# A change to a kernel

A Trainium2 kernel in Tile. Each change is traced through the code before it is run; then its result is given, and at the end why.

## The inputs

From the reference program:

~~~python
D_MODEL = 1024
BATCH = 1
SEQ = 1024
DEPTH = 1
GM_WIDTH = D_MODEL
GM_GROUPS = 8
GM_GROUP_DIM = GM_WIDTH // GM_GROUPS
GM_CHUNK = 128
SSM_D_INNER = 2 * D_MODEL
SSM_HEAD_DIM = 64
SSM_HEADS = SSM_D_INNER // SSM_HEAD_DIM
SSM_GROUPS = 8
SSM_HEADS_PER_GROUP = SSM_HEADS // SSM_GROUPS
SSM_STATE = 128
SSM_CONV = 4
SSM_CHUNK = 128
SSM_CONV_DIM = SSM_D_INNER + 2 * SSM_GROUPS * SSM_STATE
N_BRANCH = 2
SPLITS = (
    GM_WIDTH,
    2 * GM_WIDTH,
    3 * GM_WIDTH,
    3 * GM_WIDTH + SSM_D_INNER,
    3 * GM_WIDTH + SSM_D_INNER + SSM_CONV_DIM,
    3 * GM_WIDTH + SSM_D_INNER + SSM_CONV_DIM + SSM_HEADS,
    3 * GM_WIDTH + SSM_D_INNER + SSM_CONV_DIM + SSM_HEADS + D_MODEL,
)
N_IN = 3 * GM_WIDTH + SSM_D_INNER + SSM_CONV_DIM + SSM_HEADS + N_BRANCH * D_MODEL
EPS = 1e-6
kernel_name = "hybrid_gmlp_ssd_gated_merge"
_drawn_inputs = setup_inputs
def setup_inputs(seed: int = 0) -> dict:
    key = jax.random.key(seed)
    ks = jax.random.split(key, 24)
    nrm = jax.random.normal
    L, D = DEPTH, D_MODEL
    dt0 = jnp.exp(jax.random.uniform(ks[10], (L, SSM_HEADS), minval=np.log(1e-3), maxval=np.log(1e-1)))
    return {
        "x": nrm(ks[0], (BATCH, SEQ, D), jnp.float32),
        "c": nrm(ks[1], (BATCH, D), jnp.float32),
        "ada_w": nrm(ks[2], (L, D, 3 * D), jnp.float32) * D ** -0.5,
        "ada_b": 0.01 * nrm(ks[3], (L, 3 * D), jnp.float32),
        "norm_w": 1.0 + 0.1 * nrm(ks[4], (L, D), jnp.float32),
        "w_in": nrm(ks[5], (L, D, N_IN), jnp.float32) * D ** -0.5,
        "gm_ln_w": 1.0 + 0.1 * nrm(ks[6], (L, GM_WIDTH), jnp.float32),
        "gm_ln_b": 0.01 * nrm(ks[7], (L, GM_WIDTH), jnp.float32),
        "gm_ws": nrm(ks[8], (L, GM_GROUPS, GM_CHUNK, GM_CHUNK), jnp.float32) * GM_CHUNK ** -0.5,
        "gm_bs": 1.0 + 0.1 * nrm(ks[9], (L, GM_GROUPS, GM_CHUNK), jnp.float32),
        "conv_w": nrm(ks[11], (L, SSM_CONV, SSM_CONV_DIM), jnp.float32) * SSM_CONV ** -0.5,
        "conv_b": 0.01 * nrm(ks[12], (L, SSM_CONV_DIM), jnp.float32),
        "dt_bias": dt0 + jnp.log(-jnp.expm1(-dt0)),
        "a_log": jnp.log(jax.random.uniform(ks[13], (L, SSM_HEADS), minval=1.0, maxval=16.0)),
        "d_skip": 1.0 + 0.1 * nrm(ks[14], (L, SSM_HEADS), jnp.float32),
        "ssm_norm_w": 1.0 + 0.1 * nrm(ks[15], (L, SSM_D_INNER), jnp.float32),
        "w_proj_a": nrm(ks[16], (L, GM_WIDTH, D), jnp.float32) * GM_WIDTH ** -0.5,
        "w_proj_b": nrm(ks[17], (L, SSM_D_INNER, D), jnp.float32) * SSM_D_INNER ** -0.5,
        "w_out": nrm(ks[18], (L, D, D), jnp.float32) * D ** -0.5,
        "final_norm_w": 1.0 + 0.1 * nrm(ks[19], (D,), jnp.float32),
    }
def setup_inputs(seed=0):
    import zlib
    import numpy as np
    out = dict(_drawn_inputs(seed))
    spreads = {}
    factors = {'ada_b': 5.493,
     'gm_ln_w': 3.422,
     'gm_ln_b': 39.527,
     'conv_b': 24.003,
     'd_skip': 20.294,
     'gm_bs': 2.72}
    for name, (base, spread) in spreads.items():
        noise = np.random.default_rng([zlib.crc32(name.encode()), seed]).standard_normal(out[name].shape)
        drawn = base * np.exp(spread * noise) if base else spread * noise
        out[name] = __import__('jax').numpy.asarray(drawn.astype(out[name].dtype))
    for name, factor in factors.items():
        out[name] = (out[name] * factor).astype(out[name].dtype)
    return out
~~~

## The kernel

This version passes the check below. Parts that the changes do not touch are left out, as marked.

~~~python
from contextlib import ExitStack
import concourse.bass as bass
import concourse.tile as tile
from concourse import mybir
from concourse._compat import with_exitstack
from concourse.masks import make_identity
F32 = mybir.dt.float32
F32R = mybir.dt.float32r
I32 = mybir.dt.int32
AF = mybir.ActivationFunctionType
ALU = mybir.AluOpType
PSUM = bass.MemoryType.PSUM
DRAM = bass.MemoryType.DRAM
P = 128
D = 1024
S = 1024
KT = D // P
NCH = S // P
NG = 8
HPG = 4
NH = 32
HD = 64
EPS = 1e-6
# ... lines 24 to 26 left out
COL_DT = 9216
# ... lines 28 to 35 left out
):
    nc = tc.nc
    V, A, G, PE = nc.vector, nc.scalar, nc.gpsimd, nc.tensor
    ctx.enter_context(nc.allow_non_contiguous_dma(reason="small parameter vectors"))
    x, out = x[0], out[0]
    ada_w, w_in, gm_ws, gm_bs = ada_w[0], w_in[0], gm_ws[0], gm_bs[0]
# ... lines 42 to 62 left out
    pin = tc.keep_in_program_order
    def mm(acc, l, r, first=True, last=True):
        pin(PE.matmul(acc, l, r, start=first, stop=last))
# ... lines 66 to 69 left out
    def load(dst, src):
        pin(nc.sync.dma_start(dst, src))
    def store(dst, src):
        nc.scalar.dma_start(dst, src)
    ident = cst([P, P], "ident")
    make_identity(nc, ident)
    ones = cst([P, P], "ones")
    G.memset(ones, 1.0)
    tri = cst([P, P], "tri")
    G.affine_select(out=tri, in_=ones, compare_op=ALU.is_ge, fill=0.0, base=0,
                    pattern=[[1, P]], channel_multiplier=-1)
    nhalf = cst([P, NCH], "nhalf")
    V.memset(nhalf, -0.5)
    def rsqrt(dst, v, tmp):
        V.tensor_scalar(dst.bitcast(I32), v.bitcast(I32), -0.5, float(0x5F3759DF),
                        op0=ALU.mult, op1=ALU.add)
        for _ in range(3):
            V.tensor_mul(tmp, dst, dst)
            V.scalar_tensor_tensor(tmp, tmp, -0.5, v, op0=ALU.mult, op1=ALU.mult)
            V.scalar_tensor_tensor(dst, tmp, 1.5, dst, op0=ALU.add, op1=ALU.mult)
# ... lines 90 to 92 left out
    dtb = cst([P, NH], "dtb")
    abc = cst([P, NH], "abc")
    dskt = edg([P, 16], "dskt")
    dsk = cst([P, NH], "dsk")
    sc = edg([P, KT], "sc")
    dthq = cst([P, NCH * NH], "dthq")
    dde = cst([P, NCH * NH], "dde")
    nacs = cst([P, NCH * NH], "nacs")
    cd = cst([P, NCH * NH], "cd")
    ssq = cst([P, NG * NCH + 24], "ssq")
# ... lines 103 to 109 left out
    BN = ("b11", "t1", "t2", "b22", "t3", "b21", "t4")
    bop = {}
    for nm in BN:
        bop[nm] = [[hp.tile([P, 512], F32R, name=f"{nm}{v}{k}", tag=f"{nm}{v}{k}") for k in range(4)] for v in "hl"]
    KS = (0, 4, 1, 5, 2, 6, 3, 7)
    W0 = 256
    NB0 = 2
    ps0 = tc.tile_pool(name="ps0", bufs=1, space=PSUM)
    psum0 = ps0.__enter__()
    def ax(name, tag="pm"):
        return psum0.tile([P, 512], F32, name=name, tag=tag, bufs=2 if tag == "px" else 1)
    hfs = {}
    def last_split(nm):
        hi, lo, t = bop[nm][0][3], bop[nm][1][3], hfs[{"t1": (3, 0), "t2": (7, 1), "t3": (3, 1), "t4": (7, 0)}[nm]]
        pin(A.copy(hi, t))
        pin(V.tensor_sub(lo, t, f32(hi)))
# ... lines 126 to 130 left out
    with tc.tile_pool(name="p0", bufs=1, reuse_waits="tile") as p0:
        pxs = {(0, 0): ax("px0_0", "px")}
        pp = ax("pp")
        pd = ax("pd", "pd")
        accw = [psum0.tile([P, 1024], F32, name=f"acc{i}", tag=f"acc{i}") for i in range(NB0)]
        accs = [[t[:, 0:512], t[:, 512:1024]] for t in accw]
        xt = [p0.tile([P, D], F32, name=f"x{t}", tag=f"x{t}") for t in range(NCH)]
        aw, wk = {}, {}
        pms, mds, hhs = {}, {}, {}
        def aw_tile(n):
            return p0.tile([P, KT, 2, P], F32, name=f"aw{n}", tag="aw", bufs=2)
# ... lines 142 to 150 left out
        scz = p0.tile([P, KT, 32], F32, name="scz", tag="scz")
        V.memset(scz, 0.0)
        pkb = p0.tile([P, 2, P], F32, name="pkb", tag="pkb")
        V.memset(pkb[:, 0], 0.0)
        at = 0
        for src, n in [(c, 8), (norm_w, 8), (ada_b, 24)]:
            load(pk[at : at + n, :], src[0].rearrange("(r q) -> r q", q=P))
            at += n
        def load_aw(n):
            k = KS[n]
            if n:
                aw[n] = aw_tile(n)
            for j in range(2):
                load(aw[n][:, :, j, :],
                     ada_w[:, j * D + k * P : j * D + (k + 1) * P].rearrange("(k p) c -> p k c", p=P))
        def load_w0(n):
            k = KS[n]
            raw = p0.tile([P, W0], F32, name=f"w0r{n}", tag="w0r", bufs=2)
            hi = p0.tile([P, W0], F32R, name=f"w0h{n}", tag="w0h", bufs=2)
            lo = p0.tile([P, W0], F32R, name=f"w0l{n}", tag="w0l", bufs=2)
            load(raw, w_in[k * P : (k + 1) * P, COL_GA : COL_GA + W0])
            wk[n] = (raw, hi, lo)
        def split_w0(n):
            raw, hi, lo = wk[n]
            pin(A.copy(hi, raw))
            pin(V.tensor_sub(lo, raw, f32(hi)))
        def load_x(ts):
            for t in ts:
                load(xt[t], x[t * P : (t + 1) * P, :])
        load_x(range(4))
        load_aw(0)
        load_w0(0)
        load_x(range(4, NCH))
# ... lines 184 to 198 stand in the diff
        pin(V.tensor_scalar_add(par[:, 24:32], par[:, 24:32], 1.0))
        pin(A.activation(sc, par[:, 0:8], AF.Tanh, scale=0.5))
        pin(V.scalar_tensor_tensor(sc, sc, 1.0, par[:, 0:8], op0=ALU.add, op1=ALU.mult))
        pin(V.tensor_scalar_mul(sc, sc, 0.5))
        pin(V.tensor_copy(scz[:, :, 0:1], sc.unsqueeze(2)))
        def matvec(n):
            pms[n] = pm = ax(f"pm{n}")
            for i in range(KT):
                q = i % 4
# ... lines 208 to 214 stand in the diff
            for j in range(2):
                mm(pm[:, 256 + j : 257 + j], row[:, j * P : (j + 1) * P], ones[:, 0:1])
            md = p0.tile([P, 2], F32, name=f"md{n}", tag="md", bufs=3)
            pin(V.tensor_add(md[:, 0:1], pm[:, 256:257], par[:, 16 + k : 17 + k]))
            pin(V.scalar_tensor_tensor(md[:, 1:2], pm[:, 257:258], par[:, 24 + k : 25 + k], par[:, 8 + k : 9 + k],
                                       op0=ALU.add, op1=ALU.mult))
            mds[n] = md
        def transposes(n, h):
            k = KS[n]
            px = pxs[n, h] if n + h == 0 else ax(f"px{n}_{h}", "px")
            for i in range(4):
                tp(px[:, i * P : (i + 1) * P], xt[4 * h + i][:, k * P : (k + 1) * P], ident)
            pxs[n, h] = px
        def rows_of_h(n, h):
            k, md, px = KS[n], mds[n], pxs[n, h]
            if k < 4 and h:
                b12 = wide(f"b12_{k}", F32R)
                hh, hl = b12[:, 0:512], b12[:, 512:1024]
            else:
                nm = ("b11" if k < 4 else ("b21", "b22")[h])
                hh, hl = bop[nm][0][k % 4], bop[nm][1][k % 4]
            if n + h:
                hfs[k, h] = hf_tile(k, h)
            hf = hfs[k, h]
            if n + h:
                for t in (hh, hf):
                    pin(A.activation(t, px, AF.Identity, scale=md[:, 1:2], bias=md[:, 0:1]))
            else:
                pin(V.tensor_scalar(hf, px, md[:, 1:2], md[:, 0:1], op0=ALU.mult, op1=ALU.add))
                pin(V.tensor_copy(hh, hf))
            pin(V.tensor_sub(hl, hf, f32(hh)))
            hhs[n, h] = (hh, hl)
        def t_split(nm, k, t):
            hi, lo = bop[nm][0][k], bop[nm][1][k]
            A.copy(hi, t)
            V.tensor_sub(lo, t, f32(hi))
        def t_first(k):
# ... lines 252 to 254 left out
        def t_second(k):
# ... lines 256 to 258 left out
        def t_third(k):
            b21, b22 = hfs[k + 4, 0], hfs[k + 4, 1]
            V.tensor_sub(b21, b21, b22)
# ... lines 262 to 265 left out
        def last_sums(step):
            b11, b12, b21, b22 = hfs[3, 0], hfs[3, 1], hfs.get((7, 0)), hfs.get((7, 1))
            if step == 0:
                V.tensor_sub(b11, b12, b11)
            elif step == 1:
# ... lines 271 to 273 left out
            else:
                pin(V.tensor_sub(b21, b21, b22))
        def first_products(n):
            raw, wh, wl = wk[n]
            for h in halves(n):
                hh, hl = hhs[n, h]
                for lw, r in ((wh, hh), (wl, hh), (wh, hl)):
                    for i, c0 in enumerate((0, P)):
                        mm(accs[i][h], lw[:, c0 : c0 + P], r, n == 0 and lw is wh and r is hh,
                           n == KT - 1 and r is hl)
                        yield
        def dt_products(k):
# ... lines 286 to 299 stand in the diff
            part = xt[t][:, half * 512 : (half + 1) * 512]
            if eng is A:
# ... lines 302 to 341 stand in the diff
            for i in range(2):
                tp(pp[:, i * P : (i + 1) * P], pkb[:, i], ident)
            for i in range(2):
                pin(V.tensor_copy((par2, cwt)[i], pp[:, i * P : (i + 1) * P]))
# ... lines 346 to 361 stand in the diff
                    load_aw(n + 2)
                    load_w0(n + 2)
                if at == 1 and n == 1:
                    load(dtb, dt_bias.to_broadcast([P, NH]))
                    load(abc, a_log.to_broadcast([P, NH]))
                    load(dsk, d_skip.to_broadcast([P, NH]))
                if at in todo:
# ... lines 369 to 377 stand in the diff
    wspool = tc.tile_pool(name="wspool", bufs=1, reuse_waits="tile")
    wsp = wspool.__enter__()
    gmpool = tc.tile_pool(name="gmpool", bufs=1, side="right", reuse_waits="tile")
    gm = gmpool.__enter__()
    gxpool = tc.tile_pool(name="gxpool", bufs=1, side="right", reuse_waits="tile")
    gx = gxpool.__enter__()
    def first_gate(i):
        sg = wide(f"sg{i}")
        for h in range(2):
            A.activation(sg[:, h * 512 : (h + 1) * 512], accs[i][h], AF.Tanh, scale=0.5)
        later(2 + i, store, th_d[i * P : (i + 1) * P, :], sg)
    def first_dt():
        dtt = wide("dtt")[:, 0:512]
        pin(V.tensor_copy(dtt, pd))
        later(2, store, dt_d, dtt)
# ... lines 393 to 399 left out
    slot = [0]
    def later(delay, f, *a):
        tasks.append((slot[0] + delay, f, a))
# ... lines 403 to 408 left out
    def wt(name, tag, bufs, dt=F32R):
        return (wsp if tag == "ws" else wp).tile([P, 512], dt, name=name, tag=tag, bufs=bufs)
    def pair_weights(name, c1, c2):
        a = {}
        for nm, col, k0 in (("11", c1, 0), ("21", c2, 0), ("22", c2, 4), ("12", c1, 4)):
            a[nm] = t = wt(f"a{nm}{name}", "ws", 8, F32)
            load(t.rearrange("p (k c) -> p k c", k=4),
                 w_in[k0 * P : (k0 + 4) * P, col : col + P].rearrange("(k p) c -> p k c", p=P))
        s1, s2, s4 = (wt(f"s{i}{name}", "ws", 8, F32) for i in (1, 2, 4))
        s3 = a["21"]
        parts = {"p1": a["11"], "p5": s1, "p6": s2, "p3": s4, "p2": a["12"], "p7": s3, "p4": a["22"]}
        ops = {}
        def parts_of(*nms):
            for nm in nms:
                if nm not in ops:
                    ops[nm] = wt(f"{nm}{name}h", "wh", 8), wt(f"{nm}{name}l", "wl", 8)
                (hi, lo), t = ops[nm], parts[nm]
                A.copy(hi, t)
                V.tensor_sub(lo, t, f32(hi))
# ... lines 428 to 431 left out
        parts_of("p1", "p5", "p6", "p3", "p2", "p7", "p4")
        return ops
    def product(ps, l, bn, first=True):
        (lh, ll), (rh, rl) = l, bop[bn]
        for n, (lw, r) in enumerate(((lh, rh), (lh, rl), (ll, rh))):
            for k in range(4):
                pin(PE.matmul(ps, lw[:, k * P : (k + 1) * P], r[k], start=first and n + k == 0,
# ... lines 439 to 441 left out
    def pair(name, ops, done1, done2, after=None, whole=False):
        keep = pin if name in first_c1 and not p2r else lambda i: i
        after = after or (lambda n: None)
# ... lines 445 to 447 left out
        def p2():
            pz = bank(f"z{name}")
            product(pz, ops["p2"], "b21")
            out(V.tensor_add, c1[:, 0:512], c1[:, 0:512], pz)
        px = psum.tile([P, 512], F32, name=f"x{name}", tag="px", bufs=2)
        product(px, ops["p1"], "b11")
        c1 = first_c1.pop(name) if name in first_c1 else wide(f"c1{name}")
        out(A.copy, c1[:, 0:512], px)
        after(0)
        py = bank(f"y{name}")
# ... lines 458 to 460 left out
        out(A.copy, p5, py)
# ... lines 462 to 465 left out
        out(A.copy, c1[:, 512:1024], px)
# ... lines 467 to 470 left out
        if not whole:
# ... lines 472 to 478 left out
        else:
            out(A.copy, c2[:, 512:1024], px)
            V.tensor_add(c2[:, 512:1024], c2[:, 512:1024], p5)
        after(4 if whole else 5)
        if whole:
            p2()
            done1(c1)
        def p4():
            product(px, ops["p4"], "t4", False)
            out(A.copy, c2[:, 0:512], px)
# ... lines 489 to 520 left out
        A.activation(e, e, AF.Exp, scale=-1.0)
# ... lines 522 to 539 left out
        V.scalar_tensor_tensor(pl, pl, 1.0, e, op0=ALU.add, op1=ALU.mult)
        V.tensor_scalar(dtr, dtr, 0.0, 0.5, op0=ALU.max, op1=ALU.mult)
# ... lines 542 to 573 left out
        G.affine_select(out=wsn, in_=wsn, compare_op=ALU.is_ge, fill=0.0, base=0,
                        pattern=[[0, NG], [-1, P]], channel_multiplier=1)
# ... lines 576 to 657 left out
    def wb_quarter(i):
        wb_parts(i, "wba", 4, 1, wbr[i][:, 2:3])
        later(1, wb_sums, i)
    def wb_sums(i):
        raw = wbr.pop(i)
        a11, a12, a22, a21 = (raw[:, n] for n in range(4))
# ... lines 664 to 669 left out
    def v_block():
        V_OPS = (("p1", "b11", "x"), ("p5", "t1", "y"), ("p6", "t2", "x"), ("p3", "b22", "y"), ("p7", "t3", "x"),
# ... lines 672 to 685 left out
        def operands(u):
# ... lines 687 to 701 left out
            hi, lo = wt(f"{nm}v{k}h", "wh", 8), wt(f"{nm}v{k}l", "wl", 8)
# ... lines 703 to 707 left out
        live, loaded = [0], [0]
# ... lines 709 to 720 left out
        ps = {"x": [psum.tile([P, 512], F32, name=f"vx{j}", tag="px", bufs=2) for j in range(2)]}
# ... lines 722 to 725 left out
        def part(nm, j):
            return res[nm][j // 2][:, j % 2 * 512 : (j % 2 + 1) * 512]
        def finished(nm, i):
            rows, c = (0, 4)[nm[2] == "2"] + 2 * i, (0, 1)[nm[1] == "2"]
# ... lines 730 to 750 left out
        for u, (nm, k) in enumerate(units):
            _, bn, pn = V_OPS[u // 4]
            if u == 4:
                ps["y"] = [bank(f"vy{j}") for j in range(4)]
            at = [(u, n, j) for j in range(4) for n in range(3)]
            if u == 0:
                ends = [(0, 2, 0), (0, 2, 1)] + [(0, n, j) for j in (2, 3) for n in range(3)]
                at = [(i, n, j) for i in range(2) for n in range(2) for j in range(2)] + ends
            elif u == 1:
                at = [(1, 2, 0), (1, 2, 1)] + [(1, n, j) for j in (2, 3) for n in range(3)]
# ... lines 761 to 790 left out
    def mix_load(g):
        vns[g] = vn = wide(f"vm{g}")
        load(vn, v_d[g])
        for ch in range(NCH):
            cs = slice(ch * P, (ch + 1) * P)
            A.activation(vn[:, cs], vn[:, cs], AF.Identity, scale=vr[:, 1, ch : ch + 1], bias=vr[:, 2, ch : ch + 1])
    def mix(g):
# ... lines 798 to 800 left out
        for q in range(2):
            pm = bank(f"mix{g}_{q}")
# ... lines 803 to 862 left out
        for _ in range(1 if len(convs) in (1, 4, 7) else 2):
# ... lines 864 to 869 left out
    class Group:
# ... lines 871 to 960 left out
        def evacuate(self, s, yi, yn):
# ... lines 962 to 966 left out
            y1 = turn(y1_r, f"y1{nm}", F32).rearrange("p (j t) -> p j t", j=2)
# ... lines 968 to 988 left out
        def squares(self, yz, sq):
            for j in range(2):
                A.activation(sq[j], yz[:, j], AF.Square)
            G.tensor_add(sq[0], sq[0], sq[1])
        def post2(self, q, sq):
# ... lines 994 to 1001 left out
            if q == 1:
                c8 = slice(g * NCH, (g + 1) * NCH)
                G.tensor_tensor(ssq[:, c8], ssq[:, c8], nhalf, op=ALU.pow)
                if g < NG - 2:
                    later(8, self.post3)
        def post3(self):
            g = self.g
            pr = rows_bank[0](f"pr{g}")
            tp(pr[0:NCH, 0:P], ssq[:, g * NCH : (g + 1) * NCH], ident)
            row = (cwt, tri)[g % 2][0:NCH, :]
            V.tensor_copy(row, pr[0:NCH, 0:P])
            store(rs_d[g].rearrange("o (c p) -> (o c) p", p=P), row)
    groups = [Group(g) for g in range(NG)]
    rows_bank = [bank]
    order = [(2 * r + j, s) for r in range(NG // 2) for s in range(4) for j in range(2)]
    done_f, done_d = [0], [0]
    def fetch(n):
        while done_f[0] < min(n, len(order)):
            g, s = order[done_f[0]]
            groups[g].fetch(s)
            done_f[0] += 1
    def decays(n):
        while done_d[0] < min(n, len(order)):
            g, s = order[done_d[0]]
            groups[g].decay(s)
            done_d[0] += 1
    def start_ssd():
        fetch(2)
        for n in range(2):
            later(3 + 5 * n, decays, n + 1)
            g, s = order[n]
            later(13 + n, groups[g].prep, s)
# ... lines 1034 to 1036 left out
    later(216, dt_part1)
    later(30, mix_weights)
    for i in range(4):
        later(78 + (138 - 78) // 3 * i, gate_part, [2 * i, 2 * i + 1])
# ... lines 1041 to 1044 left out
    def ring(n):
        return [room.pop(0) for _ in range(n)], [0]
    def turn(r, name, dt=F32R):
        tags, at = r
        at[0] += 1
        return take(name, tags[(at[0] - 1) % len(tags)], dt)
    def ya_load(k):
        ya_tags[k] = tags = [room.pop(0) for _ in range(4)]
        yh, yl = ([take(f"y{v}{k}{i}", tags[2 * n + i]) for i in range(2)] for n, v in enumerate("hl"))
        for i in range(2):
            load(f32(yl[i]), ya_d[k][:, i * 512 : (i + 1) * 512])
        ya_raw[k] = yh, yl
    def ya_operand(k):
        yh, yl = ya_raw[k]
        for i in range(2):
            pin(A.copy(yh[i], f32(yl[i])))
# ... lines 1061 to 1063 left out
    def wa_load(dd):
        war[dd] = []
        for i in range(2):
            wr = turn(war_r[0], f"wa{dd}_{i}", F32)
            load(wr.rearrange("p (k c) -> p k c", k=4),
                 w_proj_a[i * 512 : (i + 1) * 512, dd * P : (dd + 1) * P].rearrange("(k p) c -> p k c", p=P))
            war[dd].append(wr)
    def wa_block(dd):
        was[dd] = []
        for i, wr in enumerate(war.pop(dd)):
            wh, wl = turn(wah_r[0], f"wah{dd}_{i}"), turn(wal_r[0], f"wal{dd}_{i}")
            A.copy(wh, wr)
            V.tensor_sub(wl, wr, f32(wh))
            was[dd].append((wh, wl))
    def beside(n):
# ... lines 1079 to 1081 left out
        elif n == 1:
# ... lines 1083 to 1085 left out
            more = [room.pop(0) for _ in range(2)]
            room.extend(more)
        elif n < 5:
# ... lines 1089 to 1097 left out
    held = []
# ... lines 1099 to 1108 left out
    for n, (name, _, _, d1, d2, g) in enumerate(todo):
        if n == 0:
            later(5, stats)
        if n == NPRE:
            gxpool.__exit__(None, None, None)
            prepool = tc.tile_pool(name="prepool", bufs=1, side="right", reuse_waits="tile")
            pre = prepool.__enter__()
            wb_load(0)
# ... lines 1117 to 1123 stand in the diff
            prepool.__exit__(None, None, None)
            gmpool.__exit__(None, None, None)
            w4pool.__exit__(None, None, None)
            p2rpool = tc.tile_pool(name="p2r", bufs=1, side="right", reuse_waits="tile")
            p2r = p2rpool.__enter__()
            w4[:] = [p2r, 4]
            first_c1[name] = wide(f"c1{name}")
# ... lines 1131 to 1137 left out
        if g is not None:
            later(1 if g else 3, mix, g)
            if g + 1 < NG:
                later(7, mix_load, g + 1)
# ... lines 1142 to 1149 left out
    def proj_a():
        for dd in range(KT):
            if dd + 2 < KT:
                wa_load(dd + 2)
            ths, pms = [], []
            for h in range(2):
                th = turn(tha_r, f"tha{dd}_{h}", F32)
                load(th, th_d[dd * P : (dd + 1) * P, h * 512 : (h + 1) * 512])
                ths.append(th)
                pms.append(bank(f"pma{dd}_{h}"))
            for k in range(KT):
                wh, wl = was[dd][k // 4]
                yh, yl = yas[k]
                ks = slice(k % 4 * P, (k % 4 + 1) * P)
                for n, (lw, r) in enumerate(((wh, yh), (wh, yl), (wl, yh))):
                    for h in range(2):
                        mm(pms[h], lw[:, ks], r[h], k + n == 0, k == KT - 1 and n == 2)
                    yield
                if k == 1 and dd + 1 < KT:
                    wa_block(dd + 1)
            keep = pin if dd == KT - 1 else lambda i: i
            for h in range(2):
                keep(V.scalar_tensor_tensor(ths[h], ths[h], 1.0, pms[h], op0=ALU.add, op1=ALU.mult))
            for h in range(2):
                keep(nc.scalar.dma_start(mt_d[dd][:, h * 512 : (h + 1) * 512], ths[h]))
    for r in (war_r, wah_r, wal_r):
        r[0][0].extend(room.pop(0) for _ in range(2))
# ... lines 1177 to 1191 left out
    left = [3 * KT * KT]
    def draw(n):
        for _ in range(n):
            left[0] -= next(fill, 1) is None
# ... lines 1196 to 1199 left out
    def step(n, *fs):
        for f in fs:
            item(getattr(groups[order[n][0]], f), order[n][1])
# ... lines 1203 to 1221 left out
    room.extend(tag for k in range(KT - 2) for tag in ya_tags[k])
# ... lines 1223 to 1263 left out
        nm, k = units[u]
        if nm in fresh:
# ... lines 1266 to 1268 left out
        if nm in WB:
            load(f32(t), wb_d[k][:, WB[nm]])
        else:
            raws[u] = raw = gate_slot(f"{nm}r{k}") if nm == "p1" else slot_tile(f"{nm}r{k}")
            n = k if nm == "p1" else KT + k
            load(raw, w_proj_b[n * P : (n + 1) * P, 0:512])
    def operands(u):
        nm, k = units[u]
        if nm in fresh:
# ... lines 1278 to 1280 left out
        b21, b22 = yt.get((KT + k, 0)), yt.get((KT + k, 1))
# ... lines 1282 to 1287 left out
        hi, lo = turn(bh_r, f"{nm}bh{k}"), turn(bl_r, f"{nm}bl{k}")
# ... lines 1289 to 1292 left out
        if nm not in WB:
# ... lines 1294 to 1304 left out
        elif nm == "p4":
            give(f"yn{KT + k}_0")
    def multiply(u, ps):
        nm, k = units[u]
        first = nm in ("p1", "p5", "p2", "p3")
        a, (bh, bl) = aops.pop(u), bops.pop(u)
        for j in range(4):
            js = slice(j * P, (j + 1) * P)
            for n, (v, r) in enumerate(((0, bh), (0, bl), (1, bh))):
                pin(PE.matmul(ps[j], a[:, v, js], r, start=first and n + k == 0, stop=n == 2 and k == KT - 1,
                              skip_group_check=not first))
    gates = {}
    def gate_load(b, h):
        hs = slice(h * 512, (h + 1) * 512)
        th, ma = gate_slot(f"tg{b}_{h}"), gate_slot(f"ma{b}_{h}")
        load(th, th_d[(KT + b) * P : (KT + b + 1) * P, hs])
        load(ma, mt_d[b][:, hs])
# ... lines 1322 to 1329 left out
    def leave(p):
        ap, name = p
        if name is None:
# ... lines 1333 to 1337 left out
    def split(nm, j, last=True):
        t, name = raw.pop((nm, j)) if last else raw[nm, j]
        hi, lo = place(f"{nm}h{j}"), place(f"{nm}l{j}")
        A.copy(hi[0], t)
        V.tensor_sub(lo[0], t, f32(hi[0]))
        opa[nm, j], freed[nm, j] = (hi[0], lo[0]), [hi, lo]
        if last and name:
            give(name)
    def merged(b, h, c, name):
        th, ma = gates.pop((b, h))
        j, dst = b % 4, th if c is None else c
        acc = psx[j] if c is None else c
        V.scalar_tensor_tensor(dst, th, 1.0, acc, op0=ALU.add, op1=ALU.mult)
        V.tensor_add(dst, dst, ma)
        nm = (("a11", "a21"), ("a12", "a22"))[b // 4][h]
# ... lines 1353 to 1357 left out
        elif nm == "a11":
# ... lines 1359 to 1364 left out
    def fourth(j):
        s4 = slot_tile(f"s4_{j}")
        V.tensor_sub(s4, raw["a12", j][0], raw["s2", j][0])
        raw["s4", j] = s4, f"s4_{j}"
    wor = {}
    def wo_load(nm, j):
        wor[nm, j] = t = slot_tile(f"wl{nm}{j}", F32R)
        load(f32(t), wo_d[j][:, WO[nm]])
    def wo_split(nm, j):
        hi, t = place(f"wh{nm}{j}"), wor.pop((nm, j))
        A.copy(hi[0], f32(t))
        V.tensor_sub(t, f32(t), f32(hi[0]))
        opb[nm, j] = [hi, (t, f"wl{nm}{j}")]
    rows = {}
    def row_load(t):
        rows[t] = big(f"r{t}")
        load(rows[t], x[t * P : (t + 1) * P, :])
# ... lines 1382 to 1392 left out
    room.extend(tag for k in (KT - 2, KT - 1) for tag in ya_tags[k])
    for tags, _ in (war_r[0], wah_r[0], wal_r[0], tha_r):
# ... lines 1395 to 1399 left out
    sums, more = {}, []
# ... lines 1401 to 1403 left out
    for u, (nm, k) in enumerate(units):
        if k == 0:
            if nm == "p1":
                first = {t: psb.tile([P, 512], F32, name=f"{t}p", tag=f"b{t}") for t in ('y2', 'y0', 'x0', 'x1', 'x2', 'y3', 'x3', 'y1')}
                psx, psy = ([first[f"{v}{j}"] for j in range(4)] for v in "xy")
                rows_bank[0] = lambda name: psy[("pq6_1", "pq7_1", "pr6", "pr7").index(name)]
            elif nm in ("p5", "p2"):
                psy = banks(f"y{nm}", "y")
            ps = psy if nm in ("p2", "p5", "p3") else psx
        multiply(u, ps)
        ahead(u)
        if nm == "p1" and k in (1, 2):
            late = groups[NG - 3 + k]
            late.post2(1, late.late)
# ... lines 1418 to 1425 stand in the diff
            gate_load(GATES[nm][0] + k // 2, GATES[nm][1])
        if nm == "p4":
            for at, f, a in BESIDE:
                if at == k:
                    f(*a)
        if nm in ("p7", "p2", "p4") and k % 2 == (nm != "p4"):
            merged(*more.pop(0))
        if k == KT - 1:
            for j in range(4):
                with tc.high_priority():
                    if nm in ("p1", "p3", "p5"):
                        t = slot_tile(f"{nm}_{j}")
                        A.copy(t, (psx if nm == "p1" else psy)[j])
                        sums[nm, j] = t
                    if nm == "p6":
                        V.tensor_add(sums["p3", j], sums["p3", j], psx[j])
                    elif nm == "p5":
                        V.tensor_add(sums["p3", j], sums["p3", j], sums["p5", j])
                        more.append((j, 1, sums["p3", j], f"p3_{j}"))
                    elif nm == "p7":
                        V.tensor_add(sums["p5", j], sums["p5", j], psx[j])
                        more.append((4 + j, 1, sums["p5", j], f"p5_{j}"))
                    elif nm == "p2":
                        V.tensor_add(sums["p1", j], sums["p1", j], psy[j])
                        more.append((j, 0, sums["p1", j], f"p1_{j}"))
                    elif nm == "p4":
# ... lines 1452 to 1472 stand in the diff
        tsl = slice(t * P, (t + 1) * P)
        (ah, al), (bh, bl) = opa[nm, j], [p[0] for p in opb[bn, j]]
        for n, (a, b) in enumerate(((ah, bh), (ah, bl), (al, bh))):
            pin(PE.matmul(ps, a[:, tsl], b[:, cs], start=first and n + j == 0, stop=n == 2 and j == 3,
                          skip_group_check=not first))
    def used(nm, bn, j):
        for p in freed.pop((nm, j)) + opb.pop((bn, j)):
            leave(p)
    def collect(t, c, ps, done):
        cs = slice(c * 512, (c + 1) * 512)
        r = rows[t]
        with tc.high_priority():
# ... lines 1485 to 1505 stand in the diff
                ("a22", "t4", "x", False, 4, 0, True), ("s4", "b22", "y", False, 0, 1, True),
                ("a12", "b21", "y", True, 0, 0, True))
    coming = {a[0]: b[0] for a, b in zip(PRODUCTS, PRODUCTS[1:])}
    LOADS = {"a11": ("t2",), "s1": ("t3",), "s2": ("t4", "b22"), "s3": ("b21",)}
    SPLITS = {"a11": ("t1",), "s1": ("t2",), "s2": ("t3",), "s3": ("t4", "b22"), "a22": ("b21",)}
    acc = {"x": banks("ox", "y"), "y": banks("oy", "x")}
    junk = gate_slot("junk")
    for nm, bn, pn, first, t0, c, done in PRODUCTS:
        ps = acc[pn]
        na = coming.get(nm)
        whole = slice(0, 512)
# ... lines 1517 to 1527 left out
        if nm == "a11":
            for j in range(4):
                for t in range(4):
                    out_products(ps[t], nm, bn, j, t, whole, first)
                used(nm, bn, j)
                beside(j)
            for t in range(4):
                collect(t0 + t, c, ps[t], done)
# ... lines 1536 to 1571 stand in the diff
    p2rpool.__exit__(None, None, None)
    hpool.__exit__(None, None, None)
_INS = ["x", "c", "ada_w", "ada_b", "norm_w", "w_in", "gm_ln_w", "gm_ln_b", "gm_ws", "gm_bs", "conv_w", "conv_b",
        "dt_bias", "a_log", "d_skip", "ssm_norm_w", "w_proj_a", "w_proj_b", "w_out", "final_norm_w"]
_OUTS = [((1, 1024, 1024), "float32")]
def kernel(**inputs):
    import numpy as _np
# ... lines 1579 to 1588 left out
    for i, (shape, dtype) in enumerate(_OUTS):
# ... lines 1590 to 1596 left out
~~~

## The check

Each version is built for the chip and then run in the instruction-level simulator with its race detector on. The run must end, and the outputs must be finite and agree with the reference within bounds. A version can fail by a data race, a semaphore race, a deadlock, NaN or inf, wrong values, a read of memory that it has not written, or a refusal by the build. The simulator fills memory that was never written with NaN and refuses most reads of bytes that still belong to an earlier tile. Tile gives a tile its slot at its first write; tiles of one tag take their slots in the order in which the code first writes them, while other ready work may be reordered; a deadlock over slots is found when the kernel is built.

## Change 1, to the kernel above

~~~diff
--- before.py
+++ after.py
@@ -184,15 +184,16 @@
         load_aw(1)
         load_w0(1)
         wd = p0.tile([P, KT, NH], F32, name="wd", tag="wd")
-        load(wd, w_in[:, COL_DT : COL_DT + NH].rearrange("(k p) c -> p k c", p=P))
-        at = 0
-        for src, n in [(conv_b, 32), (ssm_norm_w, 16), (gm_ln_w, 8), (gm_ln_b, 8)]:
-            load(pkb[at : at + n, 0], src[0].rearrange("(r q) -> r q", q=P))
-            at += n
-        load(pkb[:, 1], conv_w[0].rearrange("k (i q) -> (k i) q", q=P))
+        def late_loads():
+            load(wd, w_in[:, COL_DT : COL_DT + NH].rearrange("(k p) c -> p k c", p=P))
+            at = 0
+            for src, n in [(conv_b, 32), (ssm_norm_w, 16), (gm_ln_w, 8), (gm_ln_b, 8)]:
+                load(pkb[at : at + n, 0], src[0].rearrange("(r q) -> r q", q=P))
+                at += n
+            load(pkb[:, 1], conv_w[0].rearrange("k (i q) -> (k i) q", q=P))
         def warm(n):
             for _ in range(n):
-                mm(accs[1][1][:, 0:P], ident, ones)
+                mm(pd[:, 0:P], ident, ones)
         tp(pp[:, 0:P], pk, ident)
         pin(V.tensor_copy(par, pp[:, 0:P]))
         warm(36)
@@ -208,7 +209,7 @@
                 mm(pm[32 * q : 32 * q + 32, 0:256], scz[:, i, :], aw[n][:, i].rearrange("p j c -> p (j c)"),
                    i < 4, i >= 4)
             row = p0.tile([P, 256], F32, name=f"row{n}", tag="row", bufs=2)
-            pin(V.tensor_copy(row, pm[:, 0:256]) if n == 0 else A.copy(row, pm[:, 0:256]))
+            pin(A.copy(row, pm[:, 0:256]))
             mds[n] = row
         def modulation(n):
             k, pm, row = KS[n], pms[n], mds[n]
@@ -286,14 +287,14 @@
             for q, (kk, h) in enumerate(((k, 0), (k + 4, 0), (k, 1), (k + 4, 1))):
                 mm(pd[32 * q : 32 * q + 32, :], wd[:, kk, :], hfs[kk, h], k == 0, k == 3)
         def halves(n):
-            return (0, 1) if KS[n] < 4 else (1, 0)
+            return (0, 1) if KS[n] < 4 or n == 1 else (1, 0)
         sq0 = p0.tile([P, NCH], F32, name="sq0", tag="sq0")
         rs = p0.tile([P, NCH], F32, name="rs", tag="rs")
         junk = p0.tile([P, D], F32, name="junk", tag="junk")
         def square(t):
             pin(A.activation(junk, xt[t], AF.Square, accum_out=sq0[:, t : t + 1]))
-        def factors(b):
-            bs = slice(4 * b, 4 * b + 4)
+        def factors(a, b):
+            bs = slice(a, b)
             pin(V.tensor_scalar(sq0[:, bs], sq0[:, bs], 1.0 / D, EPS, op0=ALU.mult, op1=ALU.add))
             pin(G.tensor_tensor(rs[:, bs], sq0[:, bs], nhalf[:, bs], op=ALU.pow))
         def normed(t, half, eng):
@@ -302,40 +303,60 @@
                 pin(A.mul(part, part, rs[:, t : t + 1]))
             else:
                 pin(V.tensor_scalar_mul(part, part, rs[:, t : t + 1]))
-        for t in range(4):
-            square(t)
-        factors(0)
-        for t in range(4):
-            normed(t, 0, V)
+        def squares(a, b):
+            for t in range(a, b):
+                square(t)
+            factors(a, b)
+        squares(0, 3)
+        squares(3, 4)
+        for half in range(2):
+            for t in range(4):
+                normed(t, half, V)
         transposes(0, 0)
         split_w0(0)
-        for t in range(4):
+        matvec(0)
+        load_aw(2)
+        load_w0(2)
+        late_loads()
+        transposes(1, 0)
+        warm(2)
+        modulation(0)
+        rows_of_h(0, 0)
+        squares(4, 7)
+        for t in (4, 5):
+            normed(t, 0, V)
+        squares(7, 8)
+        for t in (6, 7):
+            normed(t, 0, V)
+        warm(8)
+        start = first_products(0)
+        for _ in range(6):
+            next(start)
+        warm(6)
+        matvec(1)
+        for t in (4, 5):
             normed(t, 1, V)
-        matvec(0)
-        warm(3)
-        modulation(0)
-        warm(8)
-        rows_of_h(0, 0)
-        for t in range(4, NCH):
-            square(t)
-        factors(1)
-        for half in range(2):
-            for t in range(4, NCH):
-                normed(t, half, A if t > 5 else V)
+        transposes(0, 1)
+        modulation(1)
+        rows_of_h(0, 1)
         split_w0(1)
+        for t in (6, 7):
+            normed(t, 1, V)
+        for _ in range(4):
+            next(start)
+        rows_of_h(1, 0)
+        for _ in start:
+            pass
         def prepare(n):
-            if n == 1:
+            a, b = halves(n)
+            if n == 2:
                 return {
-                    6: lambda: (warm(6), transposes(0, 1), rows_of_h(0, 1), matvec(1), warm(5)),
-                    8: lambda: (transposes(1, 1), modulation(1), rows_of_h(1, 1)),
-                    12: lambda: (transposes(1, 0), rows_of_h(1, 0)),
+                    4: lambda: (transposes(1, 1), rows_of_h(1, 1), matvec(n)),
+                    8: lambda: (transposes(n, a), modulation(n), transposes(n, b), rows_of_h(n, a), rows_of_h(n, b)),
                 }
-            a, b = halves(n)
             return {
-                1: lambda: matvec(n),
-                3: lambda: transposes(n, a),
-                5: lambda: (modulation(n), rows_of_h(n, a)),
-                9: lambda: (transposes(n, b), rows_of_h(n, b)),
+                2: lambda: (matvec(n), transposes(n, a)),
+                7: lambda: (modulation(n), transposes(n, b), rows_of_h(n, a), rows_of_h(n, b)),
             }
         def small_parameters():
             pp = ax("pp1")
@@ -346,16 +367,16 @@
             for hh in range(2):
                 part = slice(hh * HD, (hh + 1) * HD)
                 pin(V.tensor_copy(dskt[part, :], dsk.rearrange("p (i h) -> p i h", h=2)[part, :, hh]))
-        sums = {(7, 5): [(last_sums, 0)], (7, 6): [(last_sums, 1)], (7, 8): [(last_sums, 2)]}
+        sums = {(7, 9): [(last_sums, 0)], (7, 10): [(last_sums, 1)], (7, 11): [(last_sums, 2)]}
         sums |= {(5, 5): [(t_first, 2)], (5, 9): [(t_second, 2)], (6, 2): [(t_third, 2)], (6, 4): [(t_parts, 2)]}
         for k in range(2):
-            sums[2 * k + 1, 5] = [(t_first, k)]
-            sums[2 * k + 1, 9] = [(t_second, k)]
+            sums[2 * k + 1, 5 if k else 9] = [(t_first, k)]
+            sums[2 * k + 1, 9 if k else 11] = [(t_second, k)]
             sums[2 * k + 2, 5] = [(t_third, k)]
             sums[2 * k + 2, 9] = [(t_parts, k)]
         for k in range(4):
-            sums[2 * k + 1, 4] = [(dt_products, k)]
-        for n in range(KT):
+            sums[2 * k + 1, (8, 2, 2, 8)[k]] = [(dt_products, k)]
+        for n in range(1, KT):
             todo = prepare(n + 1) if n + 1 < KT else {}
             for at, _ in enumerate(first_products(n), 1):
                 if at == 1 and n + 2 < KT:
@@ -369,9 +390,9 @@
                     todo[at]()
                 for f, kk in sums.get((n, at), ()):
                     f(kk)
-                if at == 2 and 0 < n < KT - 1:
+                if at == 2 and n < KT - 1:
                     split_w0(n + 1)
-                if n == 4 and at == 6:
+                if n == 4 and at == 12:
                     small_parameters()
     wpool = tc.tile_pool(name="wpool", bufs=1, reuse_waits="tile")
     wp = wpool.__enter__()
@@ -1117,7 +1138,7 @@
             for i in range(len(halves_b)):
                 if i:
                     later(43 * i // 5, wb_load, i)
-                later(2 + 43 * i // 5, wb_quarter, i)
+                later(3 + 43 * i // 5, wb_quarter, i)
         if n == len(jobs):
             while tasks:
                 run_tasks()
@@ -1418,8 +1439,8 @@
         if nm == "p1" and k == 2:
             for tags, _ in (y1_r, ym_r):
                 room.extend(tags)
-        if nm == "p1" and k in (3, 4):
-            groups[NG - 5 + k].post3()
+        if nm == "p1" and k in (4, 6):
+            groups[NG - 4 + k // 2].post3()
         if nm == "p2" and k == 4:
             room.extend(rb_r[0])
         if k % 2 and nm in GATES:
@@ -1452,21 +1473,15 @@
                         merged(4 + j, 0, None, None)
     room.extend(bh_r[0] + bl_r[0])
     part = dthq[:, 0:16]
-    def inv_root(n, w, other=None):
+    def inv_root(n, w):
         t, y, v = (dde[:, 8 * i + n : 8 * i + n + w] for i in range(3))
-        if other is not None:
-            V.tensor_scalar(t, part[:, n : n + 1], other, 1.0 / D, op0=ALU.add, op1=ALU.mult)
-        else:
-            V.tensor_add(t, part[:, n : n + w], part[:, 8 + n : 8 + n + w])
-            V.tensor_scalar(t, t, 1.0 / D, EPS, op0=ALU.mult, op1=ALU.add)
+        V.tensor_add(t, part[:, n : n + w], part[:, 8 + n : 8 + n + w])
+        V.tensor_scalar(t, t, 1.0 / D, EPS, op0=ALU.mult, op1=ALU.add)
         V.tensor_scalar(y.bitcast(I32), t.bitcast(I32), -0.5, float(0x5F3759DF), op0=ALU.mult, op1=ALU.add)
         V.tensor_scalar_mul(v, t, -0.5)
         for _ in range(3):
-            if w == 1:
-                V.scalar_tensor_tensor(t, y, y, v, op0=ALU.mult, op1=ALU.mult)
-            else:
-                V.tensor_mul(t, y, y)
-                V.tensor_mul(t, t, v)
+            V.tensor_mul(t, y, y)
+            V.tensor_mul(t, t, v)
             V.scalar_tensor_tensor(y, t, 1.5, y, op0=ALU.add, op1=ALU.mult)
         return y
     def out_products(ps, nm, bn, j, t, cs, first):
@@ -1485,21 +1500,21 @@
             V.tensor_add(r[:, cs], r[:, cs], ps)
         if done:
             A.activation(junk, r[:, cs], AF.Square, accum_out=part[:, 8 * c + t : 8 * c + t + 1])
-            if c and t in (2, 3):
+            if c and t < 4:
                 G.tensor_mul(r[:, cs], r[:, cs], fnw[:, cs])
     def finish(t, y):
         r = rows[t]
-        if t == 2:
-            A.mul(r[:, 512:1024], r[:, 512:1024], y)
-            V.scalar_tensor_tensor(r[:, 0:512], r[:, 0:512], y, fnw[:, 0:512], op0=ALU.mult, op1=ALU.mult)
+        if t < 4:
+            pin(A.mul(r[:, 512:1024], r[:, 512:1024], y))
+            pin(V.scalar_tensor_tensor(r[:, 0:512], r[:, 0:512], y, fnw[:, 0:512], op0=ALU.mult, op1=ALU.mult))
         else:
             V.scalar_tensor_tensor(r, r, y, fnw, op0=ALU.mult, op1=ALU.mult)
         nc.sync.dma_start(out[t * P : (t + 1) * P, :], r)
     def root(t):
         v, y = (dde[:, 8 * i + t : 8 * i + t + 1] for i in range(2))
-        V.tensor_add(v, part[:, t : t + 1], part[:, 8 + t : 9 + t])
-        V.tensor_scalar(v, v, 1.0 / D, EPS, op0=ALU.mult, op1=ALU.add)
-        G.tensor_tensor(y, v, nhalf[:, 0:1], op=ALU.pow)
+        pin(V.tensor_add(v, part[:, t : t + 1], part[:, 8 + t : 9 + t]))
+        pin(V.tensor_scalar(v, v, 1.0 / D, EPS, op0=ALU.mult, op1=ALU.add))
+        pin(G.tensor_tensor(y, v, nhalf[:, 0:1], op=ALU.pow))
         return y
     PRODUCTS = (("a11", "b11", "x", True, 0, 0, False), ("s1", "t1", "y", True, 4, 1, False),
                 ("s2", "t2", "x", False, 0, 1, False), ("s3", "t3", "x", False, 4, 1, True),
@@ -1536,36 +1551,53 @@
             fnw = big("fnw")
             load(fnw, final_norm_w.unsqueeze(0).to_broadcast([P, D]))
             continue
+        if nm == "a12":
+            break
         for t in range(4):
-            if nm == "a12" and t == 3:
-                break
             for j in range(4):
                 out_products(ps[t], nm, bn, j, t, whole, first)
                 if t == 3:
                     used(nm, bn, j)
             collect(t0 + t, c, ps[t], done)
             beside(t)
-            if nm == "a12":
-                finish(t, root(t))
             if nm == "s4" and t == 0:
                 y4 = inv_root(4, 4)
             if nm == "s4":
                 finish(4 + t, y4[:, t : t + 1])
-    r = rows[3]
-    for m in range(2):
-        cs = slice(m * 256, (m + 1) * 256)
+    def last_add(t, ps, cs, total):
+        r = rows[t]
+        pin(V.tensor_add(r[:, cs], r[:, cs], ps))
+        pin(A.activation(junk[:, cs], r[:, cs], AF.Square, accum_out=total))
+    lo, hi = slice(0, 256), slice(256, 512)
+    ps, r = acc["y"], rows[3]
+    for t in range(3):
+        for j in range(4):
+            out_products(ps[t], "a12", "b21", j, t, whole, True)
+        last_add(t, ps[t], whole, part[:, t : t + 1])
+        if t == 1:
+            finish(0, y0)
+        if t == 0:
+            y0 = root(0)
+        elif t == 1:
+            y1 = root(1)
+    for m, cs in enumerate((lo, hi)):
         for j in range(4):
             out_products(acc["xy"[m]][3][:, 0:256], "a12", "b21", j, 3, cs, True)
-        V.tensor_add(r[:, cs], r[:, cs], acc["xy"[m]][3][:, 0:256])
-        A.activation(junk[:, 0:256], r[:, cs], AF.Square, accum_out=(dde[:, 32:33], part[:, 3:4])[m])
-        G.tensor_mul(r[:, cs], r[:, cs], fnw[:, cs])
-        if m == 0:
-            V.scalar_tensor_tensor(dde[:, 33:34], dde[:, 32:33], D * EPS, part[:, 11:12], op0=ALU.add, op1=ALU.add)
-    y = inv_root(3, 1, dde[:, 33:34])
-    V.tensor_scalar_mul(r[:, 0:512], r[:, 0:512], y)
+    finish(1, y1)
+    last_add(3, acc["x"][3][:, 0:256], lo, dde[:, 32:33])
+    y2 = root(2)
+    pin(G.tensor_mul(r[:, lo], r[:, lo], fnw[:, lo]))
+    pin(V.scalar_tensor_tensor(dde[:, 33:34], dde[:, 32:33], D * EPS, part[:, 11:12], op0=ALU.add, op1=ALU.add))
+    last_add(3, acc["y"][3][:, 0:256], hi, part[:, 3:4])
+    finish(2, y2)
+    v, y = dde[:, 34:35], dde[:, 35:36]
+    pin(V.tensor_scalar(v, part[:, 3:4], dde[:, 33:34], 1.0 / D, op0=ALU.add, op1=ALU.mult))
+    pin(G.tensor_tensor(y, v, nhalf[:, 0:1], op=ALU.pow))
+    pin(A.mul(r[:, 512:1024], r[:, 512:1024], y))
+    nc.scalar.dma_start(out[3 * P : 4 * P, 512:1024], r[:, 512:1024])
+    pin(V.scalar_tensor_tensor(r[:, hi], r[:, hi], y, fnw[:, hi], op0=ALU.mult, op1=ALU.mult))
+    pin(V.tensor_scalar_mul(r[:, lo], r[:, lo], y))
     nc.sync.dma_start(out[3 * P : 4 * P, 0:512], r[:, 0:512])
-    A.mul(r[:, 512:1024], r[:, 512:1024], y)
-    nc.scalar.dma_start(out[3 * P : 4 * P, 512:1024], r[:, 512:1024])
     ps3.__exit__(None, None, None)
     p2qpool.__exit__(None, None, None)
     p2xpool.__exit__(None, None, None)
~~~

### Trace

1. The hunks in order.
- Prologue: the `wd` and `pkb` loads move into `late_loads()`; `warm` writes PSUM bank `pd` instead of `accs[1][1]`.
- `matvec`: the `row` copy for n = 0 moves to ScalarE.
- `halves(1)` becomes (0, 1); `factors` takes bounds (a, b).
- Startup: squares, norms, transposes and all of `first_products(0)` are hand-ordered; `prepare` is rewritten. Tags: px (2), pm (1), aw (2), w0r/w0h/w0l (2), row (2), md (3); beside them the hf tiles.
- `sums` keys move; the loop starts at n = 1; `small_parameters` moves to (4, 12).
- `wb_quarter` delay goes 2 to 3; `post3` moves to k = 4, 6.
- `inv_root` loses `other`; `collect`, `finish`, `root` and the whole a12 tail change, with new columns `dde[:, 34:36]`.

2. Late loads. `late_loads` has its own `at`. Offsets run 0, 32, 48, 56, ending at 64, into `pkb[:, 0]`, zeroed earlier by `V.memset(pkb[:, 0], 0.0)`. First reader of `wd` is `dt_products(0)` at (1, 8); of `pkb`, `small_parameters` at (4, 12). Both come later in the code, so the dependencies are data first, read second. Closed.

3. Could warm-up garbage in `pd` reach the dt sums? All `warm` calls (36, 2, 8, 6) precede the loop. `dt_products(0)` passes `k == 0` as the start flag for each q, covering partitions 0-127 and all 512 columns. The Trainium skill's PSUM page says a `first_mm` matmul clears the bits of the bank in the quadrants it writes, then overwrites. In one quadrant, k = 0 issues only one matmul, so no start destroys a sibling. Products 1, 2, 3 accumulate. Closed. `accs[1][1]` loses its warm writes, but its first product has `n == 0 and lw is wh and r is hh`, so it starts cleanly.

4. Banks. pm 1, px 2, pd 1, acc0 and acc1 two each: 8 banks, unchanged.

5. px rotation (2). Writes go (0,0), (1,0); then `rows_of_h(0, 0)` reads the first. `transposes(0, 1)` takes its slot; `rows_of_h(0, 1)` and `rows_of_h(1, 0)` free both. At (1, 4) `transposes(1, 1)` is followed by its reader. At (1, 8) `transposes(2, a)` and `transposes(2, b)` take the two free slots, then both are read. For n = 3: (2, 2) writes a, (2, 7) writes b, then both are read. Last trip, n = 7: the same at (6, 2) and (6, 7). No third live tile.

6. pm rotation (1). `pp`, then pm0, pm1, each with `modulation` before the next `matvec`: `modulation(0)`, `matvec(1)`, `modulation(1)`, then `matvec(2)` at (1, 4), `modulation(2)` at (1, 8), `matvec(3)` at (2, 2). `ax("pp1")` in `small_parameters` also uses tag pm. Would it land between matvec(5) and modulation(5)? Those are at (4, 2) and (4, 7); pp1 is at (4, 12). Each n yields 2·3·2 = 12, so at = 12 exists. Matvec(6) is at (5, 2). Closed.

7. Weight slots. `load_aw(2)` reuses aw0 after `matvec(0)`; `load_w0(2)` reuses w0r0 after `split_w0(0)`. At (1, 1) `load_aw(3)` follows `matvec(1)` and `load_w0(3)` follows `split_w0(1)`. w0h2 is first written at (1, 2), after `for _ in start` has drained product 0. At (2, 1) aw4 follows `matvec(2)`; w0r4 follows `split_w0(2)`. At (5, 1) the last, n = 7, follows matvec(5) at (4, 2). The loop starting at 1 loads 3..7, and 0, 1, 2 are loaded by hand: complete. `split_w0` covers 0, 1, then 2..7.

8. Do the products have their operands? Six `next(start)` calls use `hhs[0, 0]`, made before. The seventh enters h = 1 and reads `hhs[0, 1]`, made by `rows_of_h(0, 1)`; four calls plus two drained equals 12. For n = 1, h = 0 is ready and `hhs[1, 1]` is set at at = 4, before the generator enters h = 1 at the seventh. For n = 2 both are set at (1, 8).

9. Norms. `transposes(0, 0)` reads columns 0:128 of x0..3; `transposes(1, 0)` has k = 4, columns 512:640, normed in half 1 for t < 4. `transposes(0, 1)` follows half 0 of t = 4..7; `transposes(1, 1)` follows half 1 of the same. Each `square(t)` precedes its `normed(t, ...)`: 3 and 7 come through `squares(3, 4)` and `squares(7, 8)`. All eight `rs` columns are written by (0,3), (3,4), (4,7), (7,8).

10. In-place Strassen sums. `dt_products` must read untouched `hfs`. k = 0: (1, 8) against `t_first` at (1, 9); `hfs[4, 1]` comes from (1, 4). k = 1: (3, 2) against (3, 5); `hfs[5, *]` from (2, 7). k = 2: (5, 2) against (5, 5). k = 3: (7, 8) against `last_sums` at 9, 10, 11. All in the right order, and the three steps keep their order.

11. hf slots. The body of `hf_tile` is left out. At (1, 8) `rows_of_h(2, b)` now precedes `t_first(0)`, where earlier it followed it. Does that need a slot only `t_first` frees? The printed step of `last_sums` writes `b11` in place as t1, and `last_split` shows t1..t4 live in the same four tiles, which suggests `t_first` frees nothing. The group-3 tiles at (2, 7) follow `t_second(0)` and `t_third(0)`, and precede `t_parts(0)`, as the second pair did before. The slot count itself cannot be formed.

12. md (3) and row (2): md3 first written at (2, 7), after `rows_of_h(0, 1)`. Closed.

13. `wb_quarter` at 3 + 43i//5: i = 0 at 3, sums at 4, next load at 8. The flush `while tasks` still precedes `prepool.__exit__`. Closed.

14. `post3`: k = 4 gives NG-4+2 = 6, k = 6 gives 7. `post2` for them ran at k = 1 and 2. Banks psy[2] and psy[3] are not replaced until p5. Readers of `rs_d[6]` and `rs_d[7]` are left out; groups 6 and 7 hold row tiles 12..15, and p1 uses tiles 0..7, so the need comes later than k = 6 unless a prefetch reaches far ahead.

15. Tail. `break` on a12 leaves `ps` rebound to `acc["y"]`, its declared pn. s4 evacuated these by `collect`; a12 starts with `first` True. For t = 0..2, `part[:, t]` gets the low half sum; `part[:, 8 + t]` came from s4. `root(0)` follows `last_add(0)`; `finish(0, y0)` runs at t = 1; y1 is set at t = 1, y2 after row 3's matmuls.
Is fnw applied once? High half: `if c and t < 4` in `collect` after Square, then only `A.mul` by y. Low half: the `scalar_tensor_tensor` with `fnw[:, 0:512]`. Rows 4..7 take fnw whole in `finish`. Row 3: `lo` by GpSimd after its Square, then y; `hi` by y and fnw; high half by `collect` then y. Once each.
Row 3 root: `dde[33]` = low sum + D·EPS + `part[11]`; v = (`part[3]` + `dde[33]`)/D, then power -0.5. That is mean + EPS. Columns 32..35 clash with neither root (0..2, 8..10) nor y4 (12..15).

16. Legality. GpSimd operands are `sq0`, `rs`, `r`, `fnw`, `dde`, `nhalf`, all SBUF; PSUM reads stay on VectorE and ScalarE, one PSUM input each. `junk[:, cs]` never exceeds 512 columns. `acc["x"][3]` was collected by a22 before its start=True write; the two row-3 pieces use different banks. Both output halves of row 3 are stored after their last write.

17. Weighing. No printed line fails. The riskiest new access is `dt_products(0)` into the warmed `pd` bank, closed by the `k == 0` start flag. What remains is the unprinted hf slot count. The forecast is a pass.

Verdict before the run: it passes the check (chance of passing: 85 in 100).

### Result

The version passed the check.

## Why change 1 passed

A near version deadlocked:

~~~text
DeadlockException: Deadlock detected!
Tile pp1_685 (needed by I-686, InstMatmult from kernel.py::67) is waiting for a slot of tag 'pm' of pool 'ps0' (bufs=1); all of that tag's slots are held by pm5_660.
If the tiles on a line above must be live at the same time, raise bufs= for their tag or give some of them another tag.
  line 1611, in kernel: with _tile.TileContext(nc, schedule_with_timeline_sim=True) as tc:
~~~

From that version to this one (the hunks that bear on the fault; 10 others are left out):

~~~diff
--- before.py
+++ after.py
@@ -391,5 +393,5 @@
                 if at == 2 and n < KT - 1:
                     split_w0(n + 1)
-                if n == 4 and at == 6:
+                if n == 4 and at == 12:
                     small_parameters()
     wpool = tc.tile_pool(name="wpool", bufs=1, reuse_waits="tile")
~~~

The easiest place to break is the one-slot PSUM tag `pm`. `ax` defaults to it, so each `pm{n}` and `pp1` share one bank. The new `prepare` moves a general n from `matvec` at 1 and `modulation` at 5 to 2 and 7. Inside loop trip 4, `pm5` is therefore live from at = 2 until `modulation(5)` reads it at at = 7.

The near version kept `if n == 4 and at == 6:` for `small_parameters`. Its `pp = ax("pp1")` is first written by a `tp` into a slot that `pm5` still holds. The reads that would free it come later in the code, and the matmuls in `mm` and the reads in `modulation` are pinned in program order. The message names this pair: `pp1_685`, needed by I-686, waits on tag `pm`, bufs=1, held by `pm5_660`.

In this version `at == 12` puts `pp1` after `modulation(5)` and before `matvec(6)` at (5, 2). Each trip yields 12 times, so the call does run. In the original kernel the same `at == 6` was safe because `modulation(5)` ran at at = 5.

The deciding rule comes from the message, the stated Tile behaviour and the pinned order: first writes of one tag follow code order, a slot is free only after its tile's last access (here its last read), and work pinned in program order behind a first write on the same engine cannot be reordered ahead of that write while it waits for the slot.

On a chip. No chip run of this version is shown, and a pass in the simulator leaves that open.

The trace in hindsight. The forecast was right. Step 6 decided it: it asked whether `pp1` lands between `matvec(5)` at (4, 2) and `modulation(5)` at (4, 7), and closed that with (4, 12) and a count of 12 yields. The last step ranked `dt_products(0)` as riskiest, though the near run shows the `pm` tag was the tight place. Step 11 left the slot count of `hf_tile` open because its body is left out, and step 14 left the readers of `rs_d` open for the same reason. The pass settles both for the simulator.

To carry over. When a change shifts the points at which tiles of a one-slot tag are written and last read, recheck every other user of that tag, helpers with a default tag included, and confirm that each first write falls after the previous tile's last pinned read.
